# A change to a kernel

A Trainium2 kernel in Tile. Each change is traced through the code before it is run; then its result is given, and at the end why.

## The inputs

From the reference program:

~~~python
D_MODEL = 1024
BATCH = 1
SEQ = 256
DEPTH = 1
HGRN_HEADS = 8
HGRN_DK = D_MODEL // HGRN_HEADS
HGRN_DV = D_MODEL // HGRN_HEADS
HGRN_CHUNK = 64
MOBA_HEADS = 8
MOBA_HD = D_MODEL // MOBA_HEADS
MOBA_BLOCK = 256
MOBA_TOPK = 3
MOBA_QCHUNK = 16
ROPE_THETA = 10000.0
D_FF = ((8 * D_MODEL + 3 * 256 - 1) // (3 * 256)) * 256
N_PROJ = 2 * HGRN_HEADS * HGRN_DK + 2 * HGRN_HEADS * HGRN_DV + 3 * MOBA_HEADS * MOBA_HD + 2 * D_MODEL
DN_ALPHA = (2.0 * DEPTH) ** 0.25
DN_BETA = (8.0 * DEPTH) ** -0.25
LN_EPS = 1e-5
RMS_EPS = 1e-6
kernel_name = 'hybrid_hgrn2_moba_deepnorm'
_drawn_inputs = setup_inputs
def setup_inputs(seed: int = 0) -> dict:
    key = jax.random.key(seed)
    ks = jax.random.split(key, 16)
    def nrm(k, shape, scale):
        return jax.random.normal(k, shape, jnp.float32) * scale
    d_a = HGRN_HEADS * HGRN_DV
    d_b = MOBA_HEADS * MOBA_HD
    return {
        'x': nrm(ks[0], (BATCH, SEQ, D_MODEL), 1.0),
        'w_in': nrm(ks[1], (DEPTH, D_MODEL, N_PROJ), D_MODEL ** -0.5),
        'lb_logits': nrm(ks[2], (DEPTH + 1, HGRN_HEADS * HGRN_DK), 0.1),
        'hgrn_norm_w': 1.0 + nrm(ks[3], (DEPTH, d_a), 0.02),
        'w_branch_a': nrm(ks[4], (DEPTH, d_a, D_MODEL), d_a ** -0.5),
        'w_branch_b': nrm(ks[5], (DEPTH, d_b, D_MODEL), d_b ** -0.5),
        'b_gate': nrm(ks[6], (DEPTH, 2 * D_MODEL), 0.1),
        'w_out': nrm(ks[7], (DEPTH, D_MODEL, D_MODEL), D_MODEL ** -0.5 * DN_BETA),
        'ln1_w': 1.0 + nrm(ks[8], (DEPTH, D_MODEL), 0.02),
        'ln1_b': nrm(ks[9], (DEPTH, D_MODEL), 0.02),
        'w_ffn_in': nrm(ks[10], (DEPTH, D_MODEL, 2 * D_FF), D_MODEL ** -0.5),
        'w_ffn_down': nrm(ks[11], (DEPTH, D_FF, D_MODEL), D_FF ** -0.5 * DN_BETA),
        'ln2_w': 1.0 + nrm(ks[12], (DEPTH, D_MODEL), 0.02),
        'ln2_b': nrm(ks[13], (DEPTH, D_MODEL), 0.02),
    }
def setup_inputs(seed=0):
    import zlib
    import numpy as np
    out = dict(_drawn_inputs(seed))
    spreads = {}
    factors = {'lb_logits': 8.0,
     'hgrn_norm_w': 24.97,
     'b_gate': 7.994,
     'ln1_w': 2.88,
     'ln1_b': 2.726,
     'ln2_w': 24.012,
     'ln2_b': 22.881,
     'w_branch_b': 3.19}
    for name, (base, spread) in spreads.items():
        noise = np.random.default_rng([zlib.crc32(name.encode()), seed]).standard_normal(out[name].shape)
        drawn = base * np.exp(spread * noise) if base else spread * noise
        out[name] = jnp.asarray(drawn.astype(out[name].dtype))
    for name, factor in factors.items():
        out[name] = (out[name] * factor).astype(out[name].dtype)
    return out
~~~

## The kernel

This version passes the check below.

~~~python
import math
from contextlib import ExitStack
import numpy as np
import concourse.bass as bass
import concourse.tile as tile
from concourse import mybir
from concourse._compat import with_exitstack
F32 = mybir.dt.float32
F32R = mybir.dt.float32r
U32 = mybir.dt.uint32
AF = mybir.ActivationFunctionType
ALU = mybir.AluOpType
PSUM = bass.MemoryType.PSUM
P = 128
T = 256
NT = T // P
D = 1024
KC = D // P
H = 8
FF = 2816
NF = FF // P
LEVELS = 7
ALPHA = 2.0 ** 0.25
LN_EPS = 1e-5
RMS_EPS = 1e-6
SCALE = P ** -0.5
NEG = -1e30
LOOKAHEAD = 3
WARM = 7 * [128] + [64]
FIRST = 256
EARLY = 4
HOLD_IN = 2
HOLD_DOWN = 3
DOWN = "PSSPSSPSPPP"
FAST = tuple(range(2, 2 + DOWN.count("S")))
PLAIN = tuple(q for q in range(NF // 2) if q not in FAST)
SEQUENCE = [(FAST if s == "S" else PLAIN)[DOWN[:i].count(s)] for i, s in enumerate(DOWN)]
C_ID = 0
C_COS = C_ID + P
C_SIN = C_COS + T
C_CAUSAL = C_SIN + T
C_MASK = C_CAUSAL + 3 * P
C_END = C_MASK + LEVELS * P
ORDER = np.concatenate([np.arange(P), np.arange(T - 1, P - 1, -1)])
def shape_constants():
    c = np.zeros((P, C_END), np.float32)
    i = np.arange(P)
    c[:, C_ID:C_ID + P] = np.eye(P, dtype=np.float32)
    c[:, C_CAUSAL:C_CAUSAL + P] = np.where(i[None, :] <= i[:, None], 0.0, NEG)
    c[:, C_CAUSAL + 2 * P:C_MASK] = np.where(i[None, :] >= i[:, None], 0.0, NEG)
    half = P // 2
    inv = np.float32(10000.0) ** (-np.arange(half, dtype=np.float32) / np.float32(half))
    ang = np.arange(T, dtype=np.float32)[:, None] * inv.astype(np.float32)[None, :]
    cos = np.cos(ang.astype(np.float64)).astype(np.float32)[ORDER].T
    sin = np.sin(ang.astype(np.float64)).astype(np.float32)[ORDER].T
    c[:, C_COS:C_COS + T] = np.concatenate([cos, cos], 0)
    c[:, C_SIN:C_SIN + T] = np.concatenate([-sin, sin], 0)
    for l in range(LEVELS):
        n = 2 ** l
        b, r = i >> (l + 1), (i >> l) & 1
        m = (b[:, None, None, None] == np.arange(64 // n)[None, :, None, None]) & \
            (r[:, None, None, None] == np.arange(2)[None, None, :, None]) & np.ones((1, 1, 1, n), bool)
        c[:, C_MASK + l * P:C_MASK + (l + 1) * P] = m.reshape(P, P)
    return c
def plan():
    tiles = []
    def add(w, k0, kn, c0, n, held=False):
        tiles.append((w, k0, kn, c0 if isinstance(c0, tuple) else (c0,), n, held))
    def feat(w, c0, n):
        for c in range(c0, c0 + n, 256):
            add(w, 0, 8, c, 256)
    def tok(w, c0, n):
        for c in range(c0, c0 + n, 512):
            add(w, 0, 4, c, 512)
            add(w, 4, 4, c, 512)
    feat("w_in", 0, 1024)
    tok("w_in", 2048, 1024)
    tok("w_in", 3072, 1024)
    tok("w_in", 6144, 512)
    tok("w_in", 8192, 1024)
    for c in range(2):
        if c == 1:
            tok("w_in", 6144 + 512, 512)
        for j in range(2 * c, 2 * c + 2):
            feat("w_in", 5120 + j * 256, 256)
            feat("w_in", 4096 + j * 256, 256)
    tok("w_in", 7168, 1024)
    tok("w_branch_a", 0, 1024)
    tok("w_branch_b", 0, 1024)
    for k in range(0, KC, 2):
        add("w_out", k, 2, 0, 1024)
    for j in range(0, EARLY, 2):
        for k in range(0, KC, 4):
            add("w_ffn_in", k, 4, (j * P, FF + j * P), 256, j < HOLD_IN)
    for j in range(EARLY, NF, 2):
        add("w_ffn_in", 0, 8, j * P, 256)
        add("w_ffn_in", 0, 8, FF + j * P, 256)
    for q in SEQUENCE:
        add("w_ffn_down", 2 * q, 2, 0, 1024)
    return tiles
@with_exitstack
def hybrid_layer_kernel(ctx: ExitStack, tc, x, xw, vecs, bias, wts, ln1_w, ln1_b, ln2_w, ln2_b, consts, out):
    nc = tc.nc
    pool = lambda name, bufs, **kw: ctx.enter_context(tc.tile_pool(name=name, bufs=bufs, **kw))
    cp = pool("cp", 1)
    wraw = pool("wraw", 3)
    whi = pool("whi", 4)
    wlo = pool("wlo", 4)
    big = pool("big", 12)
    sm = pool("sm", 2)
    klp = pool("klp", 1)
    mm = pool("mm", 4, space=PSUM)
    aux = pool("aux", 4, space=PSUM)
    def slot(name, dt=F32):
        return big.tile([P, 2048], dt, tag="s8", name=name)
    def r32(ap):
        return ap.bitcast(F32)
    class Pair:
        def __init__(self, name):
            self.parts = [slot(f"{name}{i}", F32R).rearrange("p (k u t) -> p k u t", k=KC // 2, u=2)
                          for i in range(2)]
        def __getitem__(self, key):
            u, ks, ts = key
            if isinstance(ks, int):
                i, ks = divmod(ks, KC // 2)
            else:
                i, k0 = divmod(ks.start, KC // 2)
                ks = slice(k0, k0 + ks.stop - ks.start)
            return self.parts[i][:, ks, u, ts]
        def both(self, k):
            i, k = divmod(k, KC // 2)
            return self.parts[i][:, k, :, :]
        class Part:
            def __init__(self, pair, u):
                self.pair, self.u = pair, u
            def __getitem__(self, key):
                _, ks, ts = key
                return self.pair[self.u, ks, ts]
    loads = []
    for i, (w, k0, k, _, _, held) in enumerate(plan()):
        fast = w == "w_ffn_down" and k0 // 2 in FAST
        loads += [(i, k, held, kind) for kind in (("corners", "sums") if fast else ("plain",))]
    ready = []
    corners = {}
    state = {"next": 0}
    def split(dst_h, dst_l, src):
        nc.scalar.copy(dst_h, src)
        nc.vector.tensor_sub(dst_l, src, r32(dst_h))
    def ks_of(pieces):
        at = np.cumsum((0,) + tuple(pieces))
        return [slice(int(a), int(b)) for a, b in zip(at[:-1], at[1:])]
    def stage(pieces=None, eng=nc.vector):
        i = state["next"]
        if i >= len(loads):
            return
        state["next"] += 1
        i, k, held, kind = loads[i]
        if kind != "plain":
            list(stage_fast(i, kind))
            return
        src = wts[i].rearrange("p (k c) -> p k c", k=k)
        view = lambda z: z.rearrange("p (k c) -> p k c", k=k)
        raw = view(wraw.tile([P, 2048], F32, tag="raw", name=f"raw{i}"))
        if held:
            h, l = view(slot(f"wh{i}", F32R)), view(slot(f"wl{i}", F32R))
        else:
            h = view(whi.tile([P, 2048], F32R, tag="h", name=f"wh{i}"))
            l = view(wlo.tile([P, 2048], F32R, tag="l", name=f"wl{i}"))
        for ks in ks_of(pieces or (k,)):
            nc.sync.dma_start(raw[:, ks, :], src[:, ks, :])
            nc.scalar.copy(h[:, ks, :], raw[:, ks, :])
            yield
            eng.tensor_sub(l[:, ks, :], raw[:, ks, :], r32(h[:, ks, :]))
            yield
        ready.append((h, l))
    def stage_fast(i, kind):
        view = lambda z: z.rearrange("p (b c) -> p b c", b=4)
        if kind == "corners":
            raw = corners[i] = view(wraw.tile([P, 2048], F32, tag="raw", name=f"raw{i}"))
            nc.sync.dma_start(raw, view(wts[i]))
            src, n = raw[:, 1:4, :], 3
        else:
            b = corners.pop(i)
            src, n = view(wraw.tile([P, 2048], F32, tag="raw", name=f"sum{i}")), 4
            nc.vector.tensor_sub(src[:, 0:2, :], b[:, 1:3, :], b[:, 0:1, :].to_broadcast([P, 2, 512]))
            nc.vector.tensor_add(src[:, 2, :], b[:, 2, :], src[:, 0, :])
            nc.vector.tensor_sub(src[:, 3, :], b[:, 3, :], src[:, 2, :])
            yield
        h = view(whi.tile([P, 2048], F32R, tag="h", name=f"wh{kind}{i}"))[:, 0:n, :]
        l = view(wlo.tile([P, 2048], F32R, tag="l", name=f"wl{kind}{i}"))[:, 0:n, :]
        nc.scalar.copy(h, src)
        yield
        nc.vector.tensor_sub(l, src, r32(h))
        yield
        ready.append((h, l))
    def fetch(ahead=LOOKAHEAD):
        while state["next"] < len(loads) and len(ready) < 1 + ahead:
            list(stage())
        return ready.pop(0)
    def prefetch(n):
        for _ in range(n):
            list(stage())
    xp = Pair("xp")
    xTh, xTl = Pair.Part(xp, 0), Pair.Part(xp, 1)
    vec = cp.tile([P, 3 * H], F32, tag="vec", name="vec")
    cst = cp.tile([P, C_END], F32, tag="cst", name="cst")
    ident = cst[:, C_ID:C_ID + P]
    causal = cst[:, C_CAUSAL:C_MASK]
    cos = cst[:, C_COS:C_COS + T]
    sin = cst[:, C_SIN:C_SIN + T]
    masks = cst[:, C_MASK:C_END].bitcast(U32).rearrange("p (l t) -> p l t", l=LEVELS)
    ones = cp.tile([P, P], F32R, tag="ones", name="ones")
    half = cp.tile([P, 4], F32, tag="half", name="half")
    nw = vec[:, 16:24]
    lb = cp.tile([P, 2 * H], F32, tag="lb", name="lb")
    def lower_bounds():
        lbm = cp.tile([P, 4 * H], F32, tag="lbm", name="lbm")
        nc.vector.tensor_max(lbm[:, 0:H], vec[:, 0:H], vec[:, H:2 * H])
        nc.vector.tensor_sub(lbm[:, H:2 * H], vec[:, 0:H], lbm[:, 0:H])
        nc.vector.tensor_sub(lbm[:, 2 * H:3 * H], vec[:, H:2 * H], lbm[:, 0:H])
        lbe = cp.tile([P, 4 * H], F32, tag="lbe", name="lbe")
        nc.scalar.activation(lbe[:, 0:2 * H], lbm[:, H:3 * H], AF.Exp)
        nc.vector.tensor_add(lbe[:, 2 * H:3 * H], lbe[:, 0:H], lbe[:, H:2 * H])
        nc.vector.reciprocal(lbe[:, 3 * H:4 * H], lbe[:, 2 * H:3 * H])
        nc.vector.tensor_mul(lb[:, 0:H], lbe[:, 0:H], lbe[:, 3 * H:4 * H])
        nc.vector.tensor_scalar(lb[:, H:2 * H], lb[:, 0:H], -1.0, 1.0, op0=ALU.mult, op1=ALU.add)
    def feat_pair(name, ah=None, al=None):
        ah, al = (xTh, xTl) if ah is None else (ah, al)
        wh, wl = fetch()
        ps = mm.tile([P, 2, T], F32, tag="mm", name=name)
        for f in range(2):
            feat_steps(ps[:, f, :], wh, wl, f, ah, al, range(KC))
        return ps
    def wide_pair(name, a, p, tag):
        wh, wl = fetch()
        pss = []
        for f in range(2):
            ps = p.tile([P, 2, T], F32, tag=tag, name=f"{name}{f}")
            wcol = slice(f * P, (f + 1) * P)
            for k in range(KC):
                nc.tensor.matmul(ps, wh[:, k, wcol], a.both(k), start=(k == 0), stop=False)
                nc.tensor.matmul(ps[:, 0, :], wl[:, k, wcol], a[0, k, slice(0, T)],
                                 start=False, stop=(k == KC - 1))
            pss.append(ps)
        return pss
    def feat_steps(ps, wh, wl, f, ah, al, ks, k0=0):
        wcol = slice(f * P, (f + 1) * P)
        for k in ks:
            kk = k0 + k
            nc.tensor.matmul(ps, wh[:, k, wcol], ah[:, kk, :], start=(kk == 0), stop=False)
            nc.tensor.matmul(ps, wh[:, k, wcol], al[:, kk, :], start=False, stop=False)
            nc.tensor.matmul(ps, wl[:, k, wcol], ah[:, kk, :], start=False, stop=(kk == KC - 1))
    def feat_first(pss, k, wh, wl):
        kk = k % 2
        for fs in [(0, 1), range(2, 8)] if k == 0 else [range(8)]:
            for f in fs:
                wcol = slice(f * P, (f + 1) * P)
                nc.tensor.matmul(pss[f], wh[:, kk, wcol], xTh[:, k, :], start=(k == 0), stop=False)
                nc.tensor.matmul(pss[f], wh[:, kk, wcol], xTl[:, k, :], start=False, stop=False)
            for f in fs:
                wcol = slice(f * P, (f + 1) * P)
                nc.tensor.matmul(pss[f], wl[:, kk, wcol], xTh[:, k, :], start=False, stop=False)
    def feat_last(pss, wh, wl):
        for f, ps in enumerate(pss):
            feat_steps(ps, wh, wl, f, xTh, xTl, (0, 1), KC - 2)
    def tok_chunk(name, evac, ah=None, al=None):
        ah, al = (xTh, xTl) if ah is None else (ah, al)
        pss = [mm.tile([P, 512], F32, tag="mm", name=f"{name}_{t}") for t in range(NT)]
        for q in range(2):
            wh, wl = fetch()
            for t in range(NT):
                ts = slice(t * P, (t + 1) * P)
                for k in range(4):
                    kk = 4 * q + k
                    nc.tensor.matmul(pss[t], ah[:, kk, ts], wh[:, k, :], start=(kk == 0), stop=False)
                    nc.tensor.matmul(pss[t], al[:, kk, ts], wh[:, k, :], start=False, stop=False)
                    nc.tensor.matmul(pss[t], ah[:, kk, ts], wl[:, k, :], start=False, stop=(kk == KC - 1))
            if q == 1:
                for t in range(NT):
                    evac(t, pss[t])
            yield
    halves = lambda z: z.rearrange("p (u h t) -> p u h t", u=NT, h=H)
    Fg, Kt, Qg = halves(slot("Fg")), halves(slot("Kt")), halves(slot("Qg"))
    by_half = lambda ps: ps.rearrange("p (u t) -> p u t", u=NT)
    def forget(h, ps):
        nc.scalar.activation(Kt[:, :, h, :], by_half(ps), AF.Sigmoid, scale=-1.0)
        nc.scalar.activation(Fg[:, :, h, :], by_half(ps), AF.Sigmoid)
        nc.vector.tensor_scalar(Fg[:, :, h, :], Fg[:, :, h, :], lb[:, H + h:H + h + 1], lb[:, h:h + 1],
                                op0=ALU.mult, op1=ALU.add)
    ET = mybir.EngineType
    with tc.manual_schedule(engines={ET.PE, ET.DVE, ET.Activation}):
        first = [slot(f"xw{k}")[:, 0:T + D] for k in range(KC)]
        cuts = [[0, FIRST, D], [0, D // 2, D]] + [[0, D]] * (KC - 2)
        for k in range(KC):
            cut = [0] + [T + c for c in cuts[k][1:]]
            for c0, c1 in zip(cut[:-1], cut[1:]):
                nc.sync.dma_start(first[k][:, c0:c1], xw[:, k, c0:c1])
        nc.sync.dma_start(vec, vecs)
        act = cp.tile([P, 2], F32, tag="act", name="act")
        one = nc.const_aps.tensor(1.0, [P, P], F32)
        nc.vector.memset(act, 0.0)
        nc.scalar.activation(act[:, 0:1], act[:, 1:2], AF.Exp)
        nc.scalar.copy(ones, one)
        warm = aux.tile([P, P], F32, tag="aux", name="warm")
        for n in WARM:
            nc.tensor.matmul(warm[:, 0:n], one, one[:, 0:n], start=True, stop=True)
        nc.vector.memset(half, -0.5)
        hf = [p.tile([P, T], F32, tag=tag, name=f"hf{f}")
              for f, (p, tag) in enumerate([(mm, "mm")] * 4 + [(aux, "aux")] * 4)]
        for i in range(KC // 2):
            wh, wl = [p.tile([P, 2048], F32R, tag=tag, name=f"f{tag}{i}").rearrange("p (k c) -> p k c", k=2)
                      for p, tag in ((whi, "h"), (wlo, "l"))]
            for k in range(2 * i, 2 * i + 2):
                split(xTh[:, k, :], xTl[:, k, :], first[k][:, 0:T])
                for c0, c1 in zip(cuts[k][:-1], cuts[k][1:]):
                    split(wh[:, k % 2, c0:c1], wl[:, k % 2, c0:c1], first[k][:, T + c0:T + c1])
                if k < KC - 2:
                    feat_first(hf, k, wh, wl)
        feat_last(hf, wh, wl)
        lower_bounds()
        prefetch(1)
        for f in range(8):
            forget(f, hf[f])
            if f == 3:
                prefetch(1)
    tc.keep_in_program_order(nc.sync.dma_start(cst, consts))
    for j in range(4):
        ps = feat_pair(f"hq{j}")
        sg = sm.tile([P, 2, T], F32, tag="sg", name=f"sgq{j}")
        nc.scalar.activation(sg, ps, AF.Sigmoid)
        for f in range(2):
            h = 2 * j + f
            nc.vector.scalar_tensor_tensor(Qg[:, :, h, :], by_half(ps[:, f, :]), lb[:, H + h:H + h + 1],
                                           by_half(sg[:, f, :]), op0=ALU.mult, op1=ALU.mult)
    hv = slot("hv").rearrange("p (t d) -> p t d", t=NT)
    hgs = slot("hgs").rearrange("p (t d) -> p t d", t=NT)
    yah = slot("yah", F32R).rearrange("p (h t) -> p h t", h=H)
    yal = slot("yal", F32R).rearrange("p (h t) -> p h t", h=H)
    def free_view(ap, offset, dims):
        return bass.AP(ap.tensor, ap.offset + offset, [ap.ap[0]] + dims)
    def earlier(z, n, h0=0, nh=H):
        return free_view(z, h0 * P, [[P, nh], [2 * n, 64 // n], [H * P + n, NT], [1, n]])
    def later(z, n, h0=0, nh=H):
        return free_view(z, h0 * P + n, [[P, nh], [2 * n, 64 // n], [H * P - n, NT], [1, n]])
    def hgrn_steps():
        Qt, SD = halves(slot("Qt")), halves(slot("SD"))
        Tt = slot("Tt")
        nc.vector.tensor_mul(Qt, Qg, Fg)
        up, down = slice(0, P // 2), slice(P // 2, P)
        kq, half_sum, kqp = slot("kq"), slot("hs"), slot("kqp", F32R)
        def fold(dst, src, cols, a, b):
            s = half_sum[a, cols]
            nc.scalar.copy(s, src[b, :])
            nc.vector.tensor_add(s, src[a, :], s)
            nc.scalar.copy(dst[a, :], s)
            nc.vector.tensor_sub(dst[b, :], s, r32(dst[a, :]))
        flat = lambda z: z.rearrange("p u h t -> p (u h t)")
        nc.vector.tensor_mul(kq, flat(Kt), flat(Qg))
        fold(kqp, kq, slice(0, 2048), up, down)
        yield
        for g in range(4):
            ps = aux.tile([P, 4, P], F32, tag="aux", name=f"sd{g}")
            cs = slice(g * 512, (g + 1) * 512)
            row = ps.rearrange("p h t -> p (h t)")
            nc.tensor.matmul(row, ones, kqp[:, cs], start=True, stop=True)
            nc.vector.tensor_tensor(SD[:, g // 2, 4 * (g % 2):4 * (g % 2) + 4, :], ps,
                                    ident[:, None, :].to_broadcast([P, 4, P]), op=ALU.mult)
        yield
        tot, size = Fg, NT * H * P
        off = 0
        for l in range(LEVELS):
            n = 2 ** l
            nb = 64 // n
            flat = lambda z: z.rearrange("p h b u i -> p (h b) u i")
            if l == 0:
                pr = klp.tile([P, H * P], F32, tag="kl", name="pr")
                prp = slot("prp", F32R)[:, 0:H * P]
                nc.vector.tensor_mul(pr.rearrange("p (a u i) -> p a u i", u=NT, i=n),
                                     flat(later(Qt, n)), flat(earlier(Kt, n)))
                fold(prp, pr, slice(0, H * P), down, up)
            else:
                KL = klp.tile([P, H, P], F32, tag="kl", name=f"kl{l}")
                nc.scalar.copy(KL.rearrange("p h (b u i) -> p h b u i", u=NT, i=n), earlier(Kt, n))
            for g in range(2):
                ps = aux.tile([P, 4, P], F32, tag="aux", name=f"sc{l}_{g}")
                if l == 0:
                    row, cs = ps.rearrange("p h t -> p (h t)"), slice(g * 512, (g + 1) * 512)
                    nc.tensor.matmul(row, ones, prp[:, cs], start=True, stop=True)
                for a in range(4 if l > 0 else 0):
                    h = 4 * g + a
                    nc.tensor.matmul(ps[:, a, :], KL[:, h, :], later(Qt, n, h, 1), start=True, stop=True)
                m = masks[:, l, :].rearrange("p (b u i) -> p b u i", u=NT, i=n)
                nc.vector.copy_predicated(later(SD, n, 4 * g, 4),
                                          m[:, None, :, :, :].to_broadcast([P, 4, nb, NT, n]),
                                          ps.rearrange("p a (b u i) -> p a b u i", u=NT, i=n))
            first = free_view(tot, 0, [[2, H * nb], [size // NT + 1, NT], [0, n]])
            second = free_view(tot, 1, [[2, H * nb], [size // NT - 1, NT], [0, n]])
            nc.vector.tensor_mul(flat(later(Qt, n)), flat(later(Qt, n)), first)
            nc.vector.tensor_mul(flat(earlier(Kt, n)), flat(earlier(Kt, n)), second)
            if l < LEVELS - 1:
                nxt = Tt[:, off:off + size // 2]
                nc.vector.tensor_mul(nxt, free_view(tot, 0, [[2, size // 2]]), free_view(tot, 1, [[2, size // 2]]))
                off += size // 2
                tot, size = nxt, size // 2
            yield
        SL = klp.tile([P, H, P], F32, tag="kl", name="SL")
        for g in range(2):
            ps = aux.tile([P, 4, P], F32, tag="aux", name=f"sc7_{g}")
            for a in range(4):
                nc.tensor.matmul(ps[:, a, :], Kt[:, 0, 4 * g + a, :], Qt[:, 1, 4 * g + a, :], start=True, stop=True)
            nc.scalar.copy(SL[:, 4 * g:4 * g + 4, :], ps)
        yield
        on = slot("on").rearrange("p (t d) -> p t d", t=NT)
        for g in range(2):
            for u in range(NT):
                ps = aux.tile([P, 4, P], F32, tag="aux", name=f"o{g}{u}")
                for a in range(4):
                    h = 4 * g + a
                    hd = slice(h * P, (h + 1) * P)
                    if u == 1:
                        nc.tensor.matmul(ps[:, a, :], SL[:, h, :], hv[:, 0, hd], start=True, stop=False)
                    nc.tensor.matmul(ps[:, a, :], SD[:, u, h, :], hv[:, u, hd], start=(u == 0), stop=True)
                sq = sm.tile([P, 4, P], F32, tag="sg", name=f"sq{g}{u}")
                nc.scalar.activation(sq, ps, AF.Square)
                st = sm.tile([P, 12], F32, tag="ost", name=f"ost{g}{u}")
                nc.vector.reduce_sum(st[:, 0:4], sq, axis=mybir.AxisListType.X)
                nc.vector.tensor_scalar(st[:, 4:8], st[:, 0:4], 1.0 / P, RMS_EPS, op0=ALU.mult, op1=ALU.add)
                nc.gpsimd.tensor_tensor(st[:, 8:12], st[:, 4:8], half, op=ALU.pow)
                for a in range(4):
                    hd = slice((4 * g + a) * P, (4 * g + a + 1) * P)
                    nc.vector.scalar_tensor_tensor(on[:, u, hd], ps[:, a, :], st[:, 8 + a:9 + a], hgs[:, u, hd],
                                                   op0=ALU.mult, op1=ALU.mult)
            yield
            for j in range(2):
                h0 = 4 * g + 2 * j
                pt = aux.tile([P, 2, T], F32, tag="aux", name=f"ot{g}{j}")
                for a in range(2):
                    for u in range(NT):
                        hd = slice((h0 + a) * P, (h0 + a + 1) * P)
                        nc.tensor.transpose(pt[:, a, u * P:(u + 1) * P], on[:, u, hd], ident)
                for a in range(2):
                    h = h0 + a
                    nc.scalar.activation(yah[:, h, :], pt[:, a, :], AF.Copy, scale=nw[:, h:h + 1])
                    nc.vector.scalar_tensor_tensor(yal[:, h, :], pt[:, a, :], nw[:, h:h + 1], r32(yah[:, h, :]),
                                                   op0=ALU.mult, op1=ALU.subtract)
        yield
    class Steps:
        def __init__(self):
            self.gens = []
        def step(self, n=1):
            for _ in range(n):
                while self.gens:
                    try:
                        next(self.gens[0])
                        break
                    except StopIteration:
                        self.gens.pop(0)
        def drain(self):
            while self.gens:
                self.step()
    side = Steps()
    side.gens.append(hgrn_steps())
    side.step()
    for c in range(2):
        for _ in tok_chunk(f"hi{c}", lambda t, ps: nc.scalar.copy(hv[:, t, c * 512:(c + 1) * 512], ps)):
            pass
    for c in range(2):
        cs = slice(c * 512, (c + 1) * 512)
        for q, _ in enumerate(tok_chunk(f"hg{c}", lambda t, ps: nc.scalar.activation(hgs[:, t, cs], ps, AF.Silu))):
            side.step(2 if c == 0 and q == 0 else 1)
    mv = slot("mv", F32R)
    mvh, mvl = mv[:, 0:D], mv[:, D:2 * D]
    mv1 = cp.tile([P, D], F32, tag="mv1", name="mv1")
    def values(c):
        cs = slice(c * 512, (c + 1) * 512)
        def evac(t, ps):
            if t == 0:
                split(mvh[:, cs], mvl[:, cs], ps)
            else:
                nc.scalar.copy(mv1[:, cs], ps)
        for _ in tok_chunk(f"mv{c}", evac):
            side.step()
    values(0)
    def gates(name, b0):
        bgr = cp.tile([P, D], F32, tag="bgr", name=f"b{name}")
        tc.keep_in_program_order(nc.sync.dma_start(bgr, bias[:, b0:b0 + D]))
        g = slot(name).rearrange("p (t d) -> p t d", t=NT)
        for c in range(2):
            cs = slice(c * 512, (c + 1) * 512)
            def evac(t, ps):
                nc.vector.tensor_add(g[:, t, cs], ps, bgr[:, cs])
                nc.scalar.activation(g[:, t, cs], g[:, t, cs], AF.Sigmoid)
            for _ in tok_chunk(f"{name}{c}", evac):
                side.step()
        return g
    gb = gates("gb", D)
    qT = slot("qT").rearrange("p (h t) -> p h t", h=H)
    kT = slot("kT").rearrange("p (h t) -> p h t", h=H)
    ybh = slot("ybh", F32R).rearrange("p (h t) -> p h t", h=H)
    ybl = slot("ybl", F32R).rearrange("p (h t) -> p h t", h=H)
    def rope_pair(nm, dst, j):
        if j == 0:
            ps = feat_pair(f"m{nm}{j}")
        else:
            ps = sm.tile([P, 2, T], F32, tag="sg", name=f"z{nm}{j}")
            for f, parts in enumerate(wide_pair(f"m{nm}{j}", xp, mm, "mm")):
                nc.scalar.copy(ps[:, f, :], parts[:, 1, :])
                nc.vector.tensor_add(ps[:, f, :], parts[:, 0, :], ps[:, f, :])
        hs = slice(2 * j, 2 * j + 2)
        bc = lambda z: z[:, None, :].to_broadcast([P, 2, T])
        tmp = sm.tile([P, 2, T], F32, tag="sg", name=f"rt{nm}{j}")
        nc.scalar.copy(tmp[0:64], ps[64:P])
        nc.scalar.copy(tmp[64:P], ps[0:64])
        nc.vector.tensor_mul(dst[:, hs, :], ps, bc(cos))
        nc.gpsimd.tensor_mul(tmp, tmp, bc(sin))
        nc.gpsimd.tensor_add(dst[:, hs, :], dst[:, hs, :], tmp)
    def moba_head(h):
        ps = aux.tile([P, 3 * P], F32, tag="aux", name=f"s{h}")
        nc.tensor.matmul(ps[:, 0:P], qT[:, h, 0:P], kT[:, h, 0:P], start=True, stop=True)
        nc.tensor.matmul(ps[:, P:3 * P], qT[:, h, P:T], kT[:, h, :], start=True, stop=True)
        s = sm.tile([P, 3 * P], F32, tag="ms", name=f"ms{h}")
        st = sm.tile([P, 8], F32, tag="st", name=f"st{h}")
        nc.vector.tensor_tensor(s, ps, causal, op=ALU.add)
        nc.vector.reduce_max(st[:, 0:1], s[:, 0:P], axis=mybir.AxisListType.X)
        nc.vector.reduce_max(st[:, 1:2], s[:, P:3 * P], axis=mybir.AxisListType.X)
        nc.vector.tensor_scalar(st[:, 2:4], st[:, 0:2], -SCALE, None, op0=ALU.mult)
        p = s
        nc.scalar.activation(p[:, 0:P], s[:, 0:P], AF.Exp, bias=st[:, 2:3], scale=SCALE, accum_out=st[:, 4:5])
        nc.scalar.activation(p[:, P:3 * P], s[:, P:3 * P], AF.Exp, bias=st[:, 3:4], scale=SCALE, accum_out=st[:, 5:6])
        nc.vector.reciprocal(st[:, 6:8], st[:, 4:6])
        nc.vector.tensor_scalar(p[:, 0:P], p[:, 0:P], st[:, 6:7], None, op0=ALU.mult)
        nc.vector.tensor_scalar(p[:, P:3 * P], p[:, P:3 * P], st[:, 7:8], None, op0=ALU.mult)
        yield
        pt = aux.tile([P, 3 * P], F32, tag="aux", name=f"pt{h}")
        for b in range(3):
            nc.tensor.transpose(pt[:, b * P:(b + 1) * P], p[:, b * P:(b + 1) * P], ident)
        pTh = sm.tile([P, T], F32R, tag="pTh", name=f"pTh{h}")
        pTl = sm.tile([P, T], F32R, tag="pTl", name=f"pTl{h}")
        p1 = sm.tile([P, P], F32, tag="pT", name=f"p1{h}")
        split(pTh, pTl, pt[:, 0:T])
        nc.scalar.copy(p1, pt[:, T:3 * P])
        hd = slice(h * P, (h + 1) * P)
        po = aux.tile([P, T], F32, tag="aux", name=f"po{h}")
        nc.tensor.matmul(po, mvh[:, hd], pTh, start=True, stop=False)
        nc.tensor.matmul(po, mvl[:, hd], pTh, start=False, stop=False)
        nc.tensor.matmul(po[:, P:T], mv1[:, hd], p1, start=False, stop=False)
        nc.tensor.matmul(po, mvh[:, hd], pTl, start=False, stop=True)
        split(ybh[:, h, :], ybl[:, h, :], po)
        yield
    def moba_heads(h0, n):
        heads = [moba_head(h) for h in range(h0, h0 + n)]
        next(heads[0])
        for i in range(n):
            if i < n - 1:
                next(heads[i + 1])
            next(heads[i])
            yield
    for c in range(2):
        if c == 1:
            values(1)
        for j in range(2 * c, 2 * c + 2):
            rope_pair("k", kT, j)
            side.step()
            rope_pair("q", qT, j)
            side.step()
        side.gens.append(moba_heads(4 * c, 4))
    ga = gates("ga", 0)
    side.step()
    for c in range(2):
        cs = slice(c * 512, (c + 1) * 512)
        for _ in tok_chunk(f"za{c}", lambda t, ps: nc.vector.tensor_mul(ga[:, t, cs], ps, ga[:, t, cs]), yah, yal):
            side.step()
    side.drain()
    mTh = slot("mTh", F32R).rearrange("p (k t) -> p k t", k=KC)
    mTl = slot("mTl", F32R).rearrange("p (k t) -> p k t", k=KC)
    def merge_transposed(c):
        for t in range(NT):
            pt = mm.tile([P, 4, P], F32, tag="mm", name=f"mt{c}{t}")
            for a in range(4):
                nc.tensor.transpose(pt[:, a, :], ga[:, t, c * 512 + a * P:c * 512 + (a + 1) * P], ident)
            ks, ts = slice(4 * c, 4 * c + 4), slice(t * P, (t + 1) * P)
            split(mTh[:, ks, ts], mTl[:, ks, ts], pt)
    def merge_chunk(c):
        cs = slice(c * 512, (c + 1) * 512)
        def merge(t, ps):
            nc.vector.tensor_mul(gb[:, t, cs], ps, gb[:, t, cs])
            nc.vector.tensor_add(ga[:, t, cs], ga[:, t, cs], gb[:, t, cs])
        return tok_chunk(f"zb{c}", merge, ybh, ybl)
    for _ in merge_chunk(0):
        pass
    def bcast(name, w, b):
        t = slot(name).rearrange("p (a d) -> p a d", a=2)
        nc.gpsimd.dma_start(t[:, 0, :], w[0].partition_broadcast(P))
        nc.gpsimd.dma_start(t[:, 1, :], b[0].partition_broadcast(P))
        return t
    def rows_pass(parts, lhs, t, tiles, ktot, first=0):
        ts = slice(t * P, (t + 1) * P)
        lh, ll = lhs
        for ps, n0 in parts:
            ns = slice(n0, n0 + ps.shape[1])
            for k0, wh, wl in tiles:
                for k in range(2):
                    kk = k0 + k
                    nc.tensor.matmul(ps, lh(kk)[:, ts], wh[:, k, ns], start=(kk == first), stop=False)
                    nc.tensor.matmul(ps, lh(kk)[:, ts], wl[:, k, ns], start=False, stop=False)
                    nc.tensor.matmul(ps, ll(kk)[:, ts], wh[:, k, ns], start=False, stop=(kk == ktot - 1))
    def layer_norm(name, t, parts, res, wb, r, alpha=ALPHA, store=None, more=None):
        stats = sm.tile([P, len(parts), 6], F32, tag="bst", name=f"{name}s{t}")
        for i, (ps, n0) in enumerate(parts):
            ns = slice(n0, n0 + ps.shape[1])
            nc.vector.scalar_tensor_tensor(r[:, ns], res[:, ns], alpha, ps, op0=ALU.mult, op1=ALU.add)
            if more is not None and i == len(parts) - 1:
                nc.vector.tensor_add(r[:, ns], r[:, ns], more)
            nc.vector.bn_stats(stats[:, i, :], r[:, ns])
        ag = sm.tile([P, 4], F32, tag="bag", name=f"{name}a{t}")
        nc.vector.bn_aggr(ag[:, 0:2], stats)
        nc.vector.tensor_scalar(ag[:, 2:3], ag[:, 1:2], LN_EPS, None, op0=ALU.add)
        nc.gpsimd.tensor_tensor(ag[:, 3:4], ag[:, 2:3], half[:, 0:1], op=ALU.pow)
        halves = [slice(0, 512), slice(512, D)]
        for ns in halves:
            nc.vector.scalar_tensor_tensor(r[:, ns], r[:, ns], ag[:, 0:1], wb[:, 0, ns],
                                           op0=ALU.subtract, op1=ALU.mult)
        for ns in halves:
            nc.vector.scalar_tensor_tensor(r[:, ns], r[:, ns], ag[:, 3:4], wb[:, 1, ns],
                                           op0=ALU.mult, op1=ALU.add)
            if store is not None:
                nc.sync.dma_start(store[:, ns], r[:, ns])
    def row_parts(name, widths, n0=0):
        parts = []
        for i, (p, w) in enumerate(widths):
            parts.append((p.tile([P, w], F32, tag="aux" if p is aux else "mm", name=f"{name}{i}"), n0))
            n0 += w
        return parts
    xr = slot("xr").rearrange("p (t d) -> p t d", t=NT)
    nc.gpsimd.dma_start(xr, x.rearrange("(t p) d -> p t d", p=P))
    wb1 = bcast("wb1", ln1_w, ln1_b)
    x1 = slot("x1").rearrange("p (t d) -> p t d", t=NT)
    x1p = Pair("x1p")
    apl = [slot(f"ap{i}", F32R).rearrange("p (q u k t) -> p q u k t", q=2, u=2, k=2)
           for i in range((len(PLAIN) + 1) // 2)]
    act_plain = {q: apl[i // 2][:, i % 2] for i, q in enumerate(PLAIN)}
    def fast_parts(i):
        if i == 0:
            tiles = [klp.tile([P, H * P], F32R, tag="kl", name="ash"), cp.tile([P, D], F32R, tag="bgr", name="asl")]
        else:
            both = slot(f"as{i}", F32R)
            tiles = [both[:, 0:1024], both[:, 1024:2048]]
        return [z[:, 0:7 * P].rearrange("p (b t) -> p b t", b=7) for z in tiles]
    act_fast = {}
    def norm1(t):
        layer_norm("n1", t, pss[t], xr[:, t, :], wb1, x1[:, t, :])
    def norm1_transpose(t):
        ts = slice(t * P, (t + 1) * P)
        for g in range(2):
            ps = mm.tile([P, 4, P], F32, tag="mm", name=f"x1t{t}{g}")
            for a in range(4):
                k = 4 * g + a
                nc.tensor.transpose(ps[:, a, :], x1[:, t, k * P:(k + 1) * P], ident)
            ks = slice(4 * g, 4 * g + 4)
            split(x1p[0, ks, ts], x1p[1, ks, ts], ps)
    class FfnEarly:
        def __init__(self, t, i, tiles):
            self.t, self.i, self.j, self.tiles = t, i, 2 * i, tiles
            self.ts = slice(t * P, (t + 1) * P)
            self.ps = mm.tile([P, 2, 256], F32, tag="mm", name=f"fe{self.j}{t}")
        def product(self, q):
            (wh, wl), ps, ts = self.tiles[2 * self.i + q], self.ps, self.ts
            for k in range(4):
                kk = 4 * q + k
                nc.tensor.matmul(ps, x1p[0, kk, ts], wh[:, k, :], start=(kk == 0), stop=False)
                nc.tensor.matmul(ps, x1p[1, kk, ts], wh[:, k, :], start=False, stop=False)
                nc.tensor.matmul(ps, x1p[0, kk, ts], wl[:, k, :], start=False, stop=(kk == KC - 1))
        def silu(self):
            self.sg = sm.tile([P, 256], F32, tag="sg", name=f"se{self.j}{self.t}")
            nc.scalar.activation(self.sg, self.ps[:, 0, :], AF.Silu)
            nc.vector.tensor_mul(self.sg, self.sg, self.ps[:, 1, :])
        def transpose(self):
            pt = aux.tile([P, 2, P], F32, tag="aux", name=f"fet{self.j}{self.t}")
            for a in range(2):
                nc.tensor.transpose(pt[:, a, :], self.sg[:, a * P:(a + 1) * P], ident)
            a = act_plain[self.j // 2]
            split(a[:, 0, :, self.ts], a[:, 1, :, self.ts], pt)
    lhs = (lambda kk: mTh[:, kk, :], lambda kk: mTl[:, kk, :])
    pss = [row_parts(f"wo{t}", [(aux, 512)] * 2) for t in range(NT)]
    with tc.manual_schedule(engines={ET.PE, ET.DVE, ET.Activation}):
        for q, _ in enumerate(merge_chunk(1)):
            if q == 0:
                merge_transposed(0)
        tiles = [(2 * q,) + fetch(0) for q in range(4)]
        wo = lambda t, q, parts=slice(0, 2): rows_pass(pss[t][parts], lhs, t, tiles[q:q + 1], KC)
        wo(0, 0)
        wo(0, 1)
        merge_transposed(1)
        wo(1, 0)
        prefetch(2)
        wo(0, 2)
        wo(0, 3)
        norm1(0)
        prefetch(1)
        wo(1, 1)
        wo(1, 2)
        wo(1, 3, slice(0, 1))
        norm1_transpose(0)
        late = stage()
        next(late)
        wo(1, 3, slice(1, 2))
        early = [ready.pop(0) for _ in range(3)]
        e = [[FfnEarly(t, i, early) for i in range(2)] for t in range(NT)]
        e[0][0].product(0)
        e[0][0].product(1)
        norm1(1)
        e[0][0].silu()
        list(late)
        early.append(ready.pop(0))
        e[0][1].product(0)
        norm1_transpose(1)
        prefetch(2)
        e[0][1].product(1)
        e[0][1].silu()
        e[1][0].product(0)
        e[1][0].product(1)
        e[0][0].transpose()
        e[0][1].transpose()
        e[1][0].silu()
        e[1][1].product(0)
        e[1][1].product(1)
        e[1][0].transpose()
    e[1][1].silu()
    e[1][1].transpose()
    room = slot("room").rearrange("p (n b t) -> p n b t", n=2, b=8)
    for j in range(EARLY, NF, 2):
        q = j // 2
        z = room[:, q % 2]
        gate, up = [z[:, b:b + 4, :].rearrange("p (f t) c -> p f (t c)", f=2) for b in (0, 4)]
        for nm, p, tag, s in [("g", mm, "mm", gate), ("u", aux, "aux", up)]:
            for f, ps in enumerate(wide_pair(f"f{nm}{j}", x1p, p, tag)):
                nc.scalar.copy(s[:, f, :], ps[:, 1, :])
                nc.vector.tensor_add(s[:, f, :], ps[:, 0, :], s[:, f, :])
            if nm == "g":
                nc.scalar.activation(s, s, AF.Silu)
        nc.vector.tensor_mul(gate, gate, up)
        if q in PLAIN:
            split(act_plain[q][:, 0], act_plain[q][:, 1], gate)
            continue
        nc.vector.tensor_add(z[:, 4, :], z[:, 0, :], z[:, 2, :])
        nc.vector.tensor_sub(z[:, 5, :], z[:, 4, :], z[:, 1, :])
        nc.vector.tensor_sub(z[:, 6, :], z[:, 1, :], z[:, 0, :])
        nc.vector.tensor_sub(z[:, 7, :], z[:, 3, :], z[:, 5, :])
        act_fast[q] = fast_parts(FAST.index(q))
        split(*act_fast[q], z[:, 1:8, :])
    wb2 = bcast("wb2", ln2_w, ln2_b)
    bank = lambda p, n: p.tile([P, 512], F32, tag="aux" if p is aux else "mm", name=n)
    p2, p4, p1, p5 = [bank(mm, f"wp{i}") for i in (2, 4, 1, 5)]
    p7, p3, wd0, p6 = [bank(aux, f"wp{i}") for i in (7, 3, 0, 6)]
    shared = (p1, p5, p6, p7)
    lhs = (lambda kk: act_plain[kk // 2][:, 0, kk % 2, :], lambda kk: act_plain[kk // 2][:, 1, kk % 2, :])
    late, early = [(p2, 512), (p3, 0)], [(p4, 512), (wd0, 0)]
    ends = dict(ktot=2 * PLAIN[-1] + 2, first=2 * PLAIN[0])
    def fast(q):
        ah, al = act_fast[q]
        for products in [((p1, 0, 0), (p2, 2, 2), (p3, 6, 1)),
                         ((p4, 1, 3), (p5, 3, 0), (p6, 4, 2), (p7, 5, 1))]:
            wh, wl = fetch()
            for ps, a, b in products:
                start, stop = [ps in shared and q == FAST[i] for i in (0, -1)]
                nc.tensor.matmul(ps, ah[:, a, :], wh[:, b, :], start=start, stop=False)
                nc.tensor.matmul(ps, ah[:, a, :], wl[:, b, :], start=False, stop=False)
                nc.tensor.matmul(ps, al[:, a, :], wh[:, b, :], start=False, stop=stop)
    def into_residual():
        u = slot("u").rearrange("p (b c) -> p b c", b=4)
        first, second = slice(0, 512), slice(512, D)
        res = lambda t, ns, z: nc.vector.scalar_tensor_tensor(x1[:, t, ns], x1[:, t, ns], ALPHA, z,
                                                              op0=ALU.mult, op1=ALU.add)
        nc.scalar.copy(u[:, 0, :], p1)
        res(1, second, p1)
        nc.vector.tensor_add(u[:, 1, :], p6, u[:, 0, :])
        nc.vector.tensor_add(u[:, 2, :], p7, u[:, 1, :])
        nc.vector.tensor_sub(u[:, 3, :], u[:, 1, :], p5)
        res(1, first, u[:, 3, :])
        res(0, second, u[:, 2, :])
        nc.vector.tensor_sub(u[:, 0, :], u[:, 2, :], p5)
        res(0, first, u[:, 0, :])
    held = []
    for i, q in enumerate(SEQUENCE):
        if q in FAST:
            fast(q)
            if q == FAST[-1]:
                into_residual()
            continue
        tile_q = [(2 * q,) + fetch()]
        if i < len(SEQUENCE) - HOLD_DOWN:
            rows_pass(late, lhs, 1, tile_q, **ends)
        else:
            held += tile_q
        rows_pass(early, lhs, 0, tile_q, **ends)
    y = slot("y").rearrange("p (t d) -> p t d", t=NT)
    layer_norm("n2", 0, [(wd0, 0), (p4, 512)], x1[:, 0, :], wb2, y[:, 0, :], alpha=1.0, store=out[0:P, :])
    more = aux.tile([P, 256], F32, tag="aux", name="more")
    with tc.manual_schedule(engines={ET.PE}):
        rows_pass([(p3, 0), (p2[:, 0:256], 512)], lhs, 1, held, **ends)
        rows_pass([(more, 768)], lhs, 1, held, ktot=ends["ktot"], first=held[0][0])
    layer_norm("n2", 1, [(p3, 0), (p2[:, 0:256], 512), (p2[:, 256:512], 768)], x1[:, 1, :], wb2, y[:, 1, :],
               alpha=1.0, store=out[P:T, :], more=more)
_INS = ['x', 'xw', 'vecs', 'bias', 'wts', 'ln1_w', 'ln1_b', 'ln2_w', 'ln2_b', 'consts']
def kernel(**inputs):
    import concourse.bacc as _bacc
    from concourse.bass_utils import run_bass_kernel_spmd as _run
    given = {name: np.asarray(a) for name, a in inputs.items()}
    x = given['x'][0][ORDER]
    given['x'] = x
    by_k = lambda z: z.reshape(KC, P, -1).transpose(1, 0, 2)
    given['xw'] = np.concatenate([by_k(x.T), by_k(given['w_in'][0][:, D:2 * D])], 2)
    given['vecs'] = np.concatenate([given[n].reshape(-1, P) for n in ('lb_logits', 'hgrn_norm_w')]).T
    given['bias'] = np.broadcast_to(given['b_gate'][0], (P, 2 * D))
    given['consts'] = shape_constants()
    given['wts'] = np.stack([
        np.concatenate([given[w][0][k0 * P:(k0 + kn) * P, c:c + n] for c in c0], 1)
        .reshape(kn, P, -1).transpose(1, 0, 2).reshape(P, -1)
        for w, k0, kn, c0, n, _ in plan()])
    nc = _bacc.Bacc("TRN2", target_bir_lowering=False, num_devices=1, dynamic_dma_scratch_size=4096)
    arrays, args = {}, []
    for name in _INS:
        a = np.ascontiguousarray(given[name])
        arrays[f"in_{name}_dram"] = a
        args.append(nc.dram_tensor(f"in_{name}_dram", a.shape, mybir.dt.from_np(a.dtype), kind="ExternalInput").ap())
    args.append(nc.dram_tensor("out_0_dram", (T, D), F32, kind="ExternalOutput").ap())
    with tile.TileContext(nc, schedule_with_timeline_sim=True) as tc:
        hybrid_layer_kernel(tc, *args)
    r = _run(nc, [arrays], core_ids=[0])
    got = np.empty((1, T, D), np.float32)
    got[0, ORDER] = r.results[0]["out_0_dram"]
    return got
~~~

## The check

Each version is built for the chip and then run in the instruction-level simulator with its race detector on. The run must end, and the outputs must be finite and agree with the reference within bounds. A version can fail by a data race, a semaphore race, a deadlock, NaN or inf, wrong values, a read of memory that it has not written, or a refusal by the build. The simulator fills memory that was never written with NaN and refuses most reads of bytes that still belong to an earlier tile. Tile gives a tile its slot at its first write; tiles of one tag take their slots in the order in which the code first writes them, while other ready work may be reordered; a deadlock over slots is found when the kernel is built.

## Change 1, to the kernel above

~~~diff
--- before.py
+++ after.py
@@ -31,7 +31,7 @@
 EARLY = 4
 HOLD_IN = 2
 HOLD_DOWN = 3
-DOWN = "PSSPSSPSPPP"
+DOWN = "SSPSSPSSPPP"
 FAST = tuple(range(2, 2 + DOWN.count("S")))
 PLAIN = tuple(q for q in range(NF // 2) if q not in FAST)
 SEQUENCE = [(FAST if s == "S" else PLAIN)[DOWN[:i].count(s)] for i, s in enumerate(DOWN)]
@@ -755,15 +755,18 @@
     shared = (p1, p5, p6, p7)
     lhs = (lambda kk: act_plain[kk // 2][:, 0, kk % 2, :], lambda kk: act_plain[kk // 2][:, 1, kk % 2, :])
     late, early = [(p2, 512), (p3, 0)], [(p4, 512), (wd0, 0)]
-    ends = dict(ktot=2 * PLAIN[-1] + 2, first=2 * PLAIN[0])
+    ends = dict(ktot=2 * PLAIN[-1] + 2)
+    begins = {id(ps): SEQUENCE[0] for ps in (p2, p3, p4)}
+    begins.update({id(wd0): PLAIN[0]})
+    begins.update({id(ps): FAST[0] for ps in shared})
     def fast(q):
         ah, al = act_fast[q]
         for products in [((p1, 0, 0), (p2, 2, 2), (p3, 6, 1)),
                          ((p4, 1, 3), (p5, 3, 0), (p6, 4, 2), (p7, 5, 1))]:
             wh, wl = fetch()
             for ps, a, b in products:
-                start, stop = [ps in shared and q == FAST[i] for i in (0, -1)]
-                nc.tensor.matmul(ps, ah[:, a, :], wh[:, b, :], start=start, stop=False)
+                stop = q == FAST[-1] and ps in shared
+                nc.tensor.matmul(ps, ah[:, a, :], wh[:, b, :], start=(q == begins[id(ps)]), stop=False)
                 nc.tensor.matmul(ps, ah[:, a, :], wl[:, b, :], start=False, stop=False)
                 nc.tensor.matmul(ps, al[:, a, :], wh[:, b, :], start=False, stop=stop)
     def into_residual():
@@ -789,16 +792,18 @@
             continue
         tile_q = [(2 * q,) + fetch()]
         if i < len(SEQUENCE) - HOLD_DOWN:
-            rows_pass(late, lhs, 1, tile_q, **ends)
+            for part in late:
+                rows_pass([part], lhs, 1, tile_q, first=2 * begins[id(part[0])], **ends)
         else:
             held += tile_q
-        rows_pass(early, lhs, 0, tile_q, **ends)
+        for part in early:
+            rows_pass([part], lhs, 0, tile_q, first=2 * begins[id(part[0])], **ends)
     y = slot("y").rearrange("p (t d) -> p t d", t=NT)
     layer_norm("n2", 0, [(wd0, 0), (p4, 512)], x1[:, 0, :], wb2, y[:, 0, :], alpha=1.0, store=out[0:P, :])
     more = aux.tile([P, 256], F32, tag="aux", name="more")
     with tc.manual_schedule(engines={ET.PE}):
-        rows_pass([(p3, 0), (p2[:, 0:256], 512)], lhs, 1, held, **ends)
-        rows_pass([(more, 768)], lhs, 1, held, ktot=ends["ktot"], first=held[0][0])
+        rows_pass([(p3, 0), (p2[:, 0:256], 512)], lhs, 1, held, first=None, **ends)
+        rows_pass([(more, 768)], lhs, 1, held, first=held[0][0], **ends)
     layer_norm("n2", 1, [(p3, 0), (p2[:, 0:256], 512), (p2[:, 256:512], 768)], x1[:, 1, :], wb2, y[:, 1, :],
                alpha=1.0, store=out[P:T, :], more=more)
 _INS = ['x', 'xw', 'vecs', 'bias', 'wts', 'ln1_w', 'ln1_b', 'ln2_w', 'ln2_b', 'consts']
~~~

### Trace

1. The diff, in order.
 - `DOWN` changes from "PSSPSSPSPPP" to "SSPSSPSSPPP". It drives `FAST`, `PLAIN`, `SEQUENCE`, `plan()`, `loads`, `apl`, `fast_parts` and the "s8" slots.
 - `ends` loses `first`. A dict `begins`, keyed by `id`, gives each of the eight PSUM banks its starting q.
 - `fast` takes `start` from `begins` and rewrites `stop`.
 - The loop calls `rows_pass` once per part, with `first=2 * begins[...]`.
 - The tail passes `first=None` for p3 and p2, and `first=held[0][0]` for `more`.

2. The sets, by hand. The new string has six S and five P, eleven in all, which equals NF // 2. `FAST` is 2..7 and `PLAIN` is (0,1,8,9,10). `SEQUENCE` is 2,3,0,4,5,1,6,7,8,9,10. Before, `FAST` was 2..6 and `PLAIN` was 0,1,7,8,9,10. `FfnEarly` uses `act_plain[self.j // 2]` with q 0 and 1, both still plain. `plan()` adds one w_ffn_down tile per q, so the host stack keeps its count. `loads` tests `k0 // 2 in FAST`, which gives two loads for q=7, and `fast(7)` makes two fetches. The load and fetch counts agree.

3. Activation storage. `apl` has (5+1)//2 = 3 tiles, as before. q 0,1 go to apl[0], 8,9 to apl[1], and 10 to the first half of apl[2]. The second half of apl[2] is neither written nor read. Plain kk values are 0..3 and 16..21, so `act_plain[kk // 2]` finds every key. `act_fast[7]` calls `fast_parts(5)`, a new slot "as5" of 2048 columns, and both halves are written by `split` through 7*P = 896 columns. The bytes `fast(7)` reads, indices a 0..6, are all written.

4. Do the twelve "s8" buffers suffice with one more fast slot? The peak is at q=10, when apl[2] is first written. Live then are x1, two x1p parts, apl 0..2, room and as1..as5: 1+2+3+1+5 = 12. Older tiles (xr, wb1, mTh, mTl, ga, gb and the held wh/wl slots) have their last reader earlier in the code, so they release without anything later. The fit is exact.

5. Does the next tile then block? wb2 is first written after the loop and needs a release. Both x1p parts are last read by the j=20 `wide_pair` matmuls, and room by the q=10 `split`. Neither depends on wb2. After that, x1, 3 apl, 5 as, wb2, u and y make 12, even if no fast slot is released. u is written at q=7 and y in the last layer norms. No cycle over slots forms.

6. Weight rings. Could two S at the front deadlock wraw (3), whi (4) or wlo (4)? In the last w_ffn_in fetches the lookahead stages corners2, sums2 and corners3. Corners2's raw is released once the four vector operations of sums2 have read it, and no other load lies between the two halves. `fetch` keeps at most four in ready, and the fourth h slot comes from the tile popped before, whose matmuls are already written in the code. At i=8,9,10 three tiles are held in 4 buffers and no load remains. It closes.

7. PSUM slots. mm is first written in the order p1, p2, p4, p5, and aux in the order p3, p6, p7, wd0. Each has four buffers, taken from the j=20 banks that the scalar copy and vector add evacuate before this point. `more` needs a fifth aux tile. p6 and p7 are last read in `into_residual`, at q=7, i=7, well before the held pass, so a bank is free.

8. Start flags in `fast`. At q=2 `begins` gives 2 for p2, p3 and p4 (`SEQUENCE[0]`) and for the shared p1, p5, p6 and p7 (`FAST[0]`). Each bank occurs once in the two product lists, so exactly one start matmul over all 512 columns opens each. A middle trip, q=5: none is equal, so all accumulate. q=7: none starts, and stop is set on the third matmul of the shared banks only. wd0 is not in either list. The lookup by `id` finds the same objects that `bank` returned, held alive by their names, and all eight are present.

9. Start flags in the plain passes. The Trainium skill's PSUM page says that a first-flagged matmul clears the bits over its whole bank and that later ones add where the bit is set. So a second start would erase the fast sums. For p2, p3 and p4, `first` is 4, and kk is never 4 (0..3, 16..21), so no restart occurs. For wd0, `first` is 0: kk=0 at i=2 starts it, once, and kk=1 does not. Would wd0 be missed by an earlier touch? `fast` does not write it, so P0 is its first write. Each bank has its own 2 KiB, so no start clears another's bits.

10. Last trips. i=8,9,10 are all >= 11-3, so q 8, 9, 10 are held for t=1, while early passes run t=0 through kk=21, where `stop` is kk == 22-1. The held pass adds kk 16..21 to p3 and p2[:,0:256] with `first=None`, which never equals kk. `more` starts at kk=16 = `held[0][0]` and covers columns 768..1023; p2[:,256:512] holds fast q 2..7 plus plain q 0,1. Together all eleven q reach those columns. The keyword `first` is no longer in `ends`, so no call passes it twice.

11. Values. The seven-product form is linear in q, so adding q=7 to p1..p7 leaves the combination in `into_residual` valid. That function runs at `FAST[-1]` = 7, after every shared product. x1 is then used with alpha 1.0, ALPHA having been applied there to all four quarters, each once. One more fast block adds a little rounding of hi/lo split products, of the same kind as five blocks already had.

12. Engines and races. No new operand kind appears: the matmuls read F32R SBUF and write PSUM, and evacuations stay on ScalarE and VectorE. SBUF totals stay the same because no tag grows. The riskiest change is the exact fill of twelve "s8" slots at q=10, closed by the x1p readers in `wide_pair` preceding wb2. Second is the start placement, closed by `begins` giving 2, which no plain kk reaches as 4. The forecast is a pass.

Verdict before the run: it passes the check (chance of passing: 91 in 100).

### Result

The version passed the check. It also gave the right result on a Trainium2 chip.

## Why change 1 passed

A near version read memory that it had not written, or went out of bounds:

~~~text
RuntimeError: Attempt to read data for psum tensor wp2_3765 (id: 164) accessed memory that's potentially conflicting with
  - fg181_3599 (line 238, id: 157)
~~~

From that version to this one:

~~~diff
--- before.py
+++ after.py
@@ -756,5 +756,8 @@
     lhs = (lambda kk: act_plain[kk // 2][:, 0, kk % 2, :], lambda kk: act_plain[kk // 2][:, 1, kk % 2, :])
     late, early = [(p2, 512), (p3, 0)], [(p4, 512), (wd0, 0)]
-    ends = dict(ktot=2 * PLAIN[-1] + 2, first=2 * PLAIN[0])
+    ends = dict(ktot=2 * PLAIN[-1] + 2)
+    begins = {id(ps): SEQUENCE[0] for ps in (p2, p3, p4)}
+    begins.update({id(wd0): PLAIN[0]})
+    begins.update({id(ps): FAST[0] for ps in shared})
     def fast(q):
         ah, al = act_fast[q]
@@ -763,6 +766,6 @@
             wh, wl = fetch()
             for ps, a, b in products:
-                start, stop = [ps in shared and q == FAST[i] for i in (0, -1)]
-                nc.tensor.matmul(ps, ah[:, a, :], wh[:, b, :], start=start, stop=False)
+                stop = q == FAST[-1] and ps in shared
+                nc.tensor.matmul(ps, ah[:, a, :], wh[:, b, :], start=(q == begins[id(ps)]), stop=False)
                 nc.tensor.matmul(ps, ah[:, a, :], wl[:, b, :], start=False, stop=False)
                 nc.tensor.matmul(ps, al[:, a, :], wh[:, b, :], start=False, stop=stop)
@@ -790,14 +793,16 @@
         tile_q = [(2 * q,) + fetch()]
         if i < len(SEQUENCE) - HOLD_DOWN:
-            rows_pass(late, lhs, 1, tile_q, **ends)
+            for part in late:
+                rows_pass([part], lhs, 1, tile_q, first=2 * begins[id(part[0])], **ends)
         else:
             held += tile_q
-        rows_pass(early, lhs, 0, tile_q, **ends)
+        for part in early:
+            rows_pass([part], lhs, 0, tile_q, first=2 * begins[id(part[0])], **ends)
     y = slot("y").rearrange("p (t d) -> p t d", t=NT)
     layer_norm("n2", 0, [(wd0, 0), (p4, 512)], x1[:, 0, :], wb2, y[:, 0, :], alpha=1.0, store=out[0:P, :])
     more = aux.tile([P, 256], F32, tag="aux", name="more")
     with tc.manual_schedule(engines={ET.PE}):
-        rows_pass([(p3, 0), (p2[:, 0:256], 512)], lhs, 1, held, **ends)
-        rows_pass([(more, 768)], lhs, 1, held, ktot=ends["ktot"], first=held[0][0])
+        rows_pass([(p3, 0), (p2[:, 0:256], 512)], lhs, 1, held, first=None, **ends)
+        rows_pass([(more, 768)], lhs, 1, held, first=held[0][0], **ends)
     layer_norm("n2", 1, [(p3, 0), (p2[:, 0:256], 512), (p2[:, 256:512], 768)], x1[:, 1, :], wb2, y[:, 1, :],
                alpha=1.0, store=out[P:T, :], more=more)
~~~

The new order puts two fast blocks before the first plain block. `SEQUENCE` is 2,3,0,4,5,1,6,7,8,9,10, so p2, p3 and p4 get their first matmul in `fast(2)`, not in `rows_pass`. The easiest thing to break was the start flag on these three banks, which fast and plain products share.

The line that holds it is `start=(q == begins[id(ps)])`, with `SEQUENCE[0]` = 2 for p2, p3 and p4. In the plain passes `first=2 * begins[...]` is 4. Plain kk takes only 0..3 and 16..21, so no second start follows. wd0 has no fast product and starts at kk 0.

The near version had `start` true only for `ps in shared`, and `first=2 * PLAIN[0]` = 0 for the rest. Its first matmul into p2, at q=2, therefore accumulated. The message calls this a read of wp2 over memory that conflicts with fg181, the gate tile of j=18, f=1, whose bank p2 takes over. The rule that refuses it is the check's ban on reading an earlier tile's bytes.

The Trainium skill's PSUM page says that a matmul without the first flag adds where the written bit is set, so old sums would likely enter on a chip (not run). The late start at kk 0 would also clear the bits behind the sums of q 2 and 3 (not run).

The trace in hindsight. Steps 8 and 9 decided it: one start per bank at its first product, and no later restart. Some steps contain false counts. Step 6, "the four vector operations of sums2": three read corners2's raw, two `tensor_sub` and one `tensor_add`. Step 7, "taken from the j=20 banks": each j writes two mm and two aux tiles, so the four banks of each pool come from j=18 and j=20, and the message names fg181 for p2. Step 4 counts both x1p parts as live when apl[2] is first written, but the j=20 `wide_pair` matmuls that read them last come before that write and feed it, so its twelve is an upper bound and not an exact fit. Step 12 ranks the "s8" fill as riskiest, while the near version's run points to the start flags. Steps 8 and 9 test for a missing and a second start but do not say what a missing one reads. The pass settles the twelve-slot fill and the weight rings for the build.

To carry over. When accumulation steps are reordered and several code paths write the same PSUM bank, find each bank's first matmul in the new order. Check that it carries the start flag, and that no later path's start condition can match while sums in that bank are still to be added to.
